# A change to a kernel

A Trainium2 kernel in Tile. Each change is traced through the code before it is run; then its result is given, and at the end why.

## The inputs

From the reference program:

~~~python
D_MODEL = 2048
BATCH = 1
SEQ = 256
DEPTH = 1
N_MEM = 256
MLSTM_WIDTH = D_MODEL // 2
MLSTM_HEADS = 4
MLSTM_HEAD_DIM = MLSTM_WIDTH // MLSTM_HEADS
MLSTM_CHUNK = 64
CONV_WIDTH = 4
ATTN_WIDTH = D_MODEL - MLSTM_WIDTH
ATTN_HEAD_DIM = 128
ATTN_HEADS = ATTN_WIDTH // ATTN_HEAD_DIM
DILATED_PATTERNS = ((128, 1), (512, 4), (2048, 16))
ATTN_BLOCK = 128
REL_BUCKETS = 32
REL_MAX_DISTANCE = 2048
XATTN_HEADS = 4
XATTN_HEAD_DIM = D_MODEL // XATTN_HEADS
FFN_HIDDEN = -(-8 * D_MODEL // (3 * 256)) * 256
DEEPNORM_ALPHA = (2 * DEPTH) ** 0.25
DEEPNORM_BETA = (8 * DEPTH) ** -0.25
LN_EPS = 1e-5
IN_SPLITS = (MLSTM_WIDTH, MLSTM_WIDTH, MLSTM_WIDTH, MLSTM_WIDTH, MLSTM_HEADS, MLSTM_HEADS,
             ATTN_WIDTH, ATTN_WIDTH, ATTN_WIDTH)
IN_WIDTH = sum(IN_SPLITS)
kernel_name = "hymba_mlstm_dilated_attn_deepnorm"
_drawn_inputs = setup_inputs
def setup_inputs(seed: int = 0) -> dict:
    key = jax.random.key(seed)
    ks = jax.random.split(key, 24)
    nrm = lambda k, shape, scale: jax.random.normal(k, shape, jnp.float32) * scale
    beta = DEEPNORM_BETA
    col_scales = (1.0, 1.0, beta, 1.0, 1.0, 1.0, 1.0, 1.0, beta)
    col_scale = jnp.concatenate([jnp.full((n,), s, jnp.float32) for n, s in zip(IN_SPLITS, col_scales)])
    x = nrm(ks[0], (BATCH, SEQ, D_MODEL), 1.0)
    mem = nrm(ks[1], (BATCH, N_MEM, D_MODEL), 1.0)
    w_in = nrm(ks[2], (DEPTH, D_MODEL, IN_WIDTH), D_MODEL ** -0.5) * col_scale
    forget_init = jnp.tile(jnp.linspace(3.0, 6.0, MLSTM_HEADS, dtype=jnp.float32)[None], (DEPTH, 1))
    gate_b = jnp.concatenate([nrm(ks[3], (DEPTH, MLSTM_HEADS), 0.1),
                              forget_init + nrm(ks[4], (DEPTH, MLSTM_HEADS), 0.1)], axis=-1)
    conv_w = nrm(ks[5], (DEPTH, CONV_WIDTH, 2 * MLSTM_WIDTH), CONV_WIDTH ** -0.5)
    conv_b = nrm(ks[6], (DEPTH, 2 * MLSTM_WIDTH), 0.02)
    mh_g = 1.0 + nrm(ks[7], (DEPTH, MLSTM_WIDTH), 0.02)
    rel_bias = nrm(ks[8], (REL_BUCKETS, ATTN_HEADS), 0.5)
    w_out = nrm(ks[9], (DEPTH, D_MODEL, D_MODEL), D_MODEL ** -0.5) * beta
    xq = nrm(ks[10], (DEPTH, D_MODEL, D_MODEL), D_MODEL ** -0.5)
    xk = nrm(ks[11], (DEPTH, D_MODEL, D_MODEL), D_MODEL ** -0.5)
    xv = nrm(ks[12], (DEPTH, D_MODEL, D_MODEL), D_MODEL ** -0.5) * beta
    xo = nrm(ks[13], (DEPTH, D_MODEL, D_MODEL), D_MODEL ** -0.5) * beta
    w1 = nrm(ks[14], (DEPTH, D_MODEL, FFN_HIDDEN), D_MODEL ** -0.5)
    w3 = nrm(ks[15], (DEPTH, D_MODEL, FFN_HIDDEN), D_MODEL ** -0.5)
    w2 = nrm(ks[16], (DEPTH, FFN_HIDDEN, D_MODEL), FFN_HIDDEN ** -0.5) * beta
    ln_g = 1.0 + nrm(ks[17], (DEPTH, 3, D_MODEL), 0.02)
    ln_b = nrm(ks[18], (DEPTH, 3, D_MODEL), 0.02)
    return {"x": x, "mem": mem, "w_in": w_in, "gate_b": gate_b, "conv_w": conv_w, "conv_b": conv_b,
            "mh_g": mh_g, "rel_bias": rel_bias, "w_out": w_out, "xq": xq, "xk": xk, "xv": xv,
            "xo": xo, "w1": w1, "w3": w3, "w2": w2, "ln_g": ln_g, "ln_b": ln_b}
def setup_inputs(seed=0):
    import zlib
    import numpy as np
    out = dict(_drawn_inputs(seed))
    spreads = {}
    factors = {'conv_b': 8.0, 'mh_g': 8.0, 'rel_bias': 3.089}
    for name, (base, spread) in spreads.items():
        noise = np.random.default_rng([zlib.crc32(name.encode()), seed]).standard_normal(out[name].shape)
        drawn = base * np.exp(spread * noise) if base else spread * noise
        out[name] = __import__('jax').numpy.asarray(drawn.astype(out[name].dtype))
    for name, factor in factors.items():
        out[name] = (out[name] * factor).astype(out[name].dtype)
    return out
~~~

## The kernel

This version passes the check below. Parts that the changes do not touch are left out, as marked.

~~~python
import math
from contextlib import ExitStack
import numpy as np
import concourse.bass as bass
import concourse.tile as tile
from concourse import mybir
from concourse._compat import with_exitstack
from concourse.masks import make_identity
F32 = mybir.dt.float32
F32R = mybir.dt.float32r
ACT = mybir.ActivationFunctionType
ALU = mybir.AluOpType
# ... lines 13 to 15 left out
P = 128
D = 2048
S = 256
KT = D // P
FFN = 5632
HT = FFN // P
MH, MD = 4, 256
AH, AD = 8, 128
XH, XD = 4, 512
BUCKETS = 32
MAX_DIST = 2048
ALPHA = 2.0 ** 0.25
EPS = 1e-5
NEG = -1.0e30
U = 2 * S - 1
W = 1024
NSLOT, RAW, SPLIT = 34, 3, 5
LAG, HEAD, POOLED, LAG2 = 6, 8, 5, 8
WARM = 2
SEVENS = (2, 4, 6, 8, 10, 13, 15, 17)
VALUES = (1, 4, 6)
# ... lines 37 to 43 stand in the diff
MIXED_O, PLAN_XO = (1, 3), ([0, 2, 4, (1,), 5, (3,), 6, 7], [0, (1,), 2, (3,), 4, 5, 6, 7])
PLAN_XV = ([0, 2, (1,), 3, (4,), 5, (6,), 7], [0, (1,), 2, (4,), 3, (6,), 5, 7])
MIX_Y, MIX_M, MIX_O, LN0, X1, REST0 = (1, 3, 6), (1, 5, 9), (0, 2, 10), 0, 2, 8
CROSS = (
    (1, 4), (2, 4), (4, 0), (4, 3), (4, 4), (5, 4), (6, 4), (7, 0), (7, 4), (9, 0), (9, 4), (10, 0), (10, 4)
)
CROSS_LAST = (
    (0, 4), (0, 4), (2, 0), (2, 4), (1, 4), (3, 3), (3, 4), (4, 0), (4, 4), (6, 0), (6, 4), (7, 0), (7, 4)
)
EARLY, GATED, TURN, MIX = 0, 1, 3, 5
REST = (0, 0, 0, 0, 1, 1, 2, 2, 3, 3, 4, 4, 5, 14, 15, 20, 21)
MIXING = (0, 0, 22)
# ... lines 56 to 59 left out
def decoder_layer(ctx: ExitStack, tc: tile.TileContext, A):
    nc = tc.nc
    V, SC, G, T = nc.vector, nc.scalar, nc.gpsimd, nc.tensor
    CONV = V
    const = ctx.enter_context(tc.tile_pool(name="const", bufs=1))
    up = ctx.enter_context(tc.tile_pool(name="up", bufs=1))
    wp = ctx.enter_context(tc.tile_pool(name="wp", bufs=SPLIT))
    small = ctx.enter_context(tc.tile_pool(name="small", bufs=4))
    pg = ctx.enter_context(tc.tile_pool(name="pg", bufs=5, space=PSUM))
    ps = ctx.enter_context(tc.tile_pool(name="ps", bufs=3, space=PSUM))
    dram = ctx.enter_context(tc.tile_pool(name="dram", bufs=1, space=DRAM))
# ... lines 71 to 78 left out
    def slot(name):
        if len(free_halves) < 3 and free_slots:
            t = big(name, F32)
            i, _ = held.pop(id(t))
            pair = {"i": i, "free": 2}
            for c in range(2):
                free_halves.append((t[:, c * 512 : (c + 1) * 512], pair))
        t, pair = free_halves.pop(0)
        pair["free"] -= 1
        held[id(t)] = (pair, t)
        return t
    def free(*tiles):
        for t in tiles:
            where, _ = held.pop(id(t))
            if isinstance(where, int):
                free_slots.append(where)
                continue
            where["free"] += 1
            if where["free"] == 2:
                free_halves[:] = [x for x in free_halves if x[1] is not where]
                free_slots.append(where["i"])
            else:
                free_halves.append((t, where))
    def bank(name):
        return pg.tile([P, 512], F32, tag="g", name=name)
    def sbank(name):
        return ps.tile([P, 512], F32, tag="s", name=name)
    def as_f32(t):
        return t.bitcast(F32)
    latest = {}
    def split(hi, lo, src):
        SC.copy(hi, src)
        latest["lo"] = V.tensor_tensor(out=lo, in0=src, in1=as_f32(hi), op=ALU.subtract).ins
    def upper_part(hi, lo, src):
        SC.copy(hi, src)
        return lambda: V.tensor_tensor(out=lo, in0=src, in1=as_f32(hi), op=ALU.subtract)
    def split_rows(src, name):
        t = big(name)
        split(t[:, :512], t[:, 512:], src)
        return t
    class Operand:
        def __init__(self, name):
            self.name, self.parts, self.mixed = name, {}, {}
# ... lines 122 to 126 left out
        def put(self, j, src):
            split(*self.views(j), src.rearrange("p (s t) -> p s t", s=2))
        def mix(self, j, src):
            d = slot(f"{self.name}d{j}")
            a11, a21, a12, a22 = (src[:, i * P : (i + 1) * P] for i in range(4))
            s1, s3, s2, s4 = (d[:, i * P : (i + 1) * P] for i in range(4))
            V.tensor_tensor(out=s1, in0=a21, in1=a22, op=ALU.subtract)
            V.tensor_tensor(out=s3, in0=a11, in1=a21, op=ALU.subtract)
            V.tensor_tensor(out=s2, in0=a11, in1=s1, op=ALU.subtract)
            V.tensor_tensor(out=s4, in0=a12, in1=s2, op=ALU.subtract)
            self.mixed[j] = split_rows(d, f"{self.name}m{j}")
            free(d)
        def mix_again(self, j):
            r = slot(f"{self.name}r{j}")
            hi, lo = (as_f32(v) for v in self.views(j))
# ... lines 142 to 144 left out
        def of_product(self, i, j, x):
            plain = {"P1": (0, 0), "P2": (1, 0), "Q4": (1, P)}
            if i in plain:
                s, a = plain[i]
                return self.get(2 * j + s, x, a, P)
            at = x * 512 + ("P5", "P7", "Q6", "P3").index(i) * P
            return self.mixed[j][:, at : at + P]
        def free(self, j):
            free(self.parts.pop(j))
            if j in self.mixed:
                free(self.mixed.pop(j))
        def get(self, kt, x, a=0, n=S):
            at = (kt % 2) * 512 + x * S + a
            return self.parts[kt // 2][:, at : at + n]
        def both(self, kt):
            return self.parts[kt // 2][:, (kt % 2) * 512 : (kt % 2 + 1) * 512]
    def loader(op, src):
        def load(j):
# ... lines 163 to 168 left out
    def fetch(src, name):
        def get(b):
            w = wp.tile([P, 2, W], F32, tag="w", name=f"{name}w{b}", bufs=RAW)
            nc.sync.dma_start(out=w, in_=src[b])
            return w
        return get
    def fetch_pair(src, name):
        def get(b):
            w = wp.tile([P, 2, W], F32, tag="w", name=f"{name}w{b}", bufs=RAW)
            for c in range(2):
                nc.sync.dma_start(
                    out=w[:, :, c * 512 : (c + 1) * 512],
                    in_=src[c][b // 2][:, b % 2].rearrange("p (s c) -> p s c", s=2),
                )
            return w
        return get
    def plain(get, b, name, kept=()):
# ... lines 186 to 191 left out
                wh = wp.tile([P, W], F32R, tag="wh", name=f"{name}h{n}")
                wl = wp.tile([P, W], F32R, tag="wl", name=f"{name}l{n}")
# ... lines 194 to 196 left out
    def weights(src, n, name, load=None):
        for b in range(n // 2):
            if load:
                load(b if n == KT else 2 * b)
            first = load is not None and b == 0
            w = wp.tile([P, 2, W], F32, tag="w", name=f"{name}w{b}", bufs=RAW)
            if first:
                for c in range(2):
                    cs = slice(c * 512, (c + 1) * 512)
                    nc.sync.dma_start(out=w[:, 0, cs], in_=src[b][:, 0, cs])
                if n < KT:
                    load(1)
                nc.sync.dma_start(out=w[:, 1], in_=src[b][:, 1])
            else:
                nc.sync.dma_start(out=w, in_=src[b])
            for i in range(2):
                at = 2 * b + i
                if load and n < KT:
                    load(at)
                wh = wp.tile([P, W], F32R, tag="wh", name=f"{name}h{at}")
                wl = wp.tile([P, W], F32R, tag="wl", name=f"{name}l{at}")
                halves = (slice(0, 512), slice(512, 1024))
                for cs in halves if first and i == 0 else (slice(0, 1024),):
                    split(wh[:, cs], wl[:, cs], w[:, i, cs])
                yield at, wh, wl
# ... lines 222 to 232 left out
    def gemm_tokens(op, src, nkt, name, load=None, last=False):
        banks = token_banks(name)
        for n, wh, wl in weights(src, nkt, name, load):
# ... lines 236 to 248 left out
        V.tensor_tensor(out=t2[:, :512], in0=t[:, :512], in1=q[:, 3], op=ALU.add)
        V.tensor_tensor(out=t2[:, 512:], in0=t2[:, :512], in1=q[:, 2], op=ALU.add)
        for to, x, n in (("P1", w[:, 0], 1), (("P2", "P3"), w[:, 1], 2), (("P5", "P7"), t, 2), (("Q6", "Q4"), t2, 2)):
            wh = wp.tile([P, W], F32R, tag="wh", name=f"{name}h{b}")
            wl = wp.tile([P, W], F32R, tag="wl", name=f"{name}l{b}")
# ... lines 254 to 258 left out
    def gemm_seven(op, get, nkt, name, plan, early, order=None, kept=range(0), last=False, leave=False, between=None):
        order = order or list(range(nkt))
        of = {i: bank(f"{name}{i}") for i in ("P2", "P3", "Q4", "E", "P1")}
        of |= {i: sbank(f"{name}{i}") for i in ("P5", "P7", "Q6")}
        banks = [[of["P2"], of["P3"]], [of["Q4"], of["E"]]]
# ... lines 264 to 269 left out
        def tile_products(m, n, wh, wl, cols=range(2)):
# ... lines 271 to 315 left out
    class Stream:
        def __init__(self, ahead):
            self.ahead, self.tiles, self.work = ahead, [], {}
        def tile(self, prepare, first, second=None):
            self.tiles.append((prepare, first, second))
            return len(self.tiles) - 1
        def at(self, t, place, f, *args):
            self.work.setdefault((t, place), []).append((f, args))
        def run(self):
            waiting = iter(self.tiles)
# ... lines 326 to 333 left out
            for t, (_, first, second) in enumerate(self.tiles):
# ... lines 335 to 346 left out
    class Group:
        turns = 0
        def __init__(self, stream, op, get, name, plan, order=None, last=False, kept=()):
            self.op, self.get, self.name, self.last, self.kept, self.behind = op, get, name, last, kept, []
            self.order = order or list(range(2 * len(plan)))
            self.begun, self.w, self.of = set(), {}, None
            self.final = [b for b in plan if isinstance(b, int)][-1]
            self.final7 = [b for b in plan if not isinstance(b, int)][-1][0]
            self.begin = len(stream.tiles)
            for step in plan:
                (self.plain if isinstance(step, int) else self.seven)(stream, step)
            self.end = len(stream.tiles) - 1
        def banks(self):
            return [[self.of[i] for i in pair] for pair in (("P2", "P3"), ("Q4", "E"))]
        def product(self, to, lhsT, rhs, end):
            if self.of is None:
# ... lines 363 to 365 left out
                self.of = {i: bank(f"{self.name}{i}") for i in names[n:] + names[:n]}
                self.of |= {i: sbank(f"{self.name}{i}") for i in ("P5", "P7", "Q6")}
            T.matmul(self.of[to], lhsT, rhs, start=to not in self.begun, stop=end)
            self.begun.add(to)
        def plain(self, stream, b):
            for i in range(2):
                n, parts = 2 * b + i, []
                def prepare(i=i, n=n, parts=parts):
                    if i == 0:
                        self.w[b] = self.get(b)
                    if n in self.kept:
                        parts += [big(f"{self.name}{x}{n}") for x in "hl"]
                    else:
                        parts += [wp.tile([P, W], F32R, tag=f"w{x}", name=f"{self.name}{x}{n}") for x in "hl"]
                    return upper_part(*parts, self.w[b][:, i])
                def products(m, cols=range(2), n=n, parts=parts):
                    wh, wl = parts
                    xh, xl = (self.op.get(self.order[n], x, m * P, P) for x in (0, 1))
                    to = (("P2", "P3"), ("Q4", "E"))[m]
                    for c in cols:
                        cs = slice(c * 512, (c + 1) * 512)
                        self.product(to[c], xh, wh[:, cs], False)
                        self.product(to[c], xh, wl[:, cs], False)
                    for c in cols:
                        self.product(to[c], xl, wh[:, c * 512 : (c + 1) * 512], n == 2 * self.final + 1)
                    if m and 1 in cols and n in self.kept:
                        free(*parts)
                    if m and n % 2 and self.last and 1 in cols:
                        self.op.free(self.order[n] // 2)
                if n in self.kept:
                    stream.tile(prepare, lambda p=products: p(0))
                    self.behind.append(lambda c, p=products: p(1, (c,)))
                else:
                    stream.tile(prepare, lambda p=products: p(0), lambda p=products: p(1))
        def seven(self, stream, step):
            (b,) = step
            j, s = self.order[2 * b] // 2, {}
            def into(parts, x, n=2):
                parts += [wp.tile([P, W], F32R, tag=f"w{i}", name=f"{self.name}{i}{b}") for i in "hl"]
                return upper_part(*(p[:, : 512 * n] for p in parts), x[:, : 512 * n])
            def one(parts):
                s["w"], s["t"] = self.get(b), big(f"{self.name}t{b}", F32)
# ... lines 408 to 424 left out
            for prepare, to in ((one, ("P1",)), (two, ("P2", "P3")), (three, ("P5", "P7")), (four, ("Q6", "Q4"))):
                parts = []
                def products(to=to, parts=parts):
                    wh, wl = parts
                    for i, k in enumerate(to):
                        cs = slice(i * 512, (i + 1) * 512)
                        xh, xl = (self.op.of_product(k, j, x) for x in (0, 1))
                        self.product(k, xh, wh[:, cs], False)
                        self.product(k, xh, wl[:, cs], False)
                        self.product(k, xl, wh[:, cs], b == self.final7 and k in ("P1", "P5", "P7", "Q6"))
                    if self.last and "Q4" in to:
                        self.op.free(j)
                t = stream.tile(lambda f=prepare, p=parts: f(p), products)
# ... lines 438 to 476 stand in the diff
            if s == 0:
                self.t[j] = slot(f"{self.name}t{j}")
                self.rows.append(slot(f"{self.name}r{j}"))
            t, r, b, cs = self.t[j], self.rows[j], self.banks[2 * j + s], slice(s * S, (s + 1) * S)
            SC.copy(t[:, cs], b[:, S:])
# ... lines 482 to 514 stand in the diff
            for m in range(2):
                at = (2 * j + s) * P
                T.transpose(pt[:, s * S + m * P : s * S + (m + 1) * P], rows[m][:, at : at + P], ident)
        return pt
    ident = const.tile([P, P], F32, tag="ident", name="ident")
    make_identity(nc, ident)
    tri = const.tile([P, P], F32, tag="tri", name="tri")
    V.memset(tri, 0.0)
    G.affine_select(
        out=tri, in_=tri, pattern=[[1, P]], compare_op=ALU.is_ge, fill=NEG, base=0, channel_multiplier=-1
    )
    idle, pw = slot("idle"), sbank("pw")
    G.memset(idle, 0.0)
    for _ in range(WARM):
        T.matmul(pw, idle[:, :P], idle, start=True, stop=True)
    free(idle)
    ones = const.tile([P, 1], F32, tag="ones", name="ones")
# ... lines 532 to 545 stand in the diff
        nc.sync.dma_start(out=line, in_=gs)
        free(oh_t, gs_t)
        rows = dram.tile([P, AH * U], F32, tag="rows", name="rows")
# ... lines 549 to 555 stand in the diff
                nc.sync.dma_start(
                    out=t[:, at : at + n],
                    in_=bass.AP(
                        rows.tensor, rows.offset + h * U + P - 1 + lo, [[AH * U - 1, P], [1, n]]
# ... lines 560 to 566 stand in the diff
            self.h, self.operands, self.pair = h, operands, pair
        def scores(self):
            q, k, self.v = self.operands()
            sc = self.sc = sbank(f"sc{self.h}")
            T.matmul(sc[:, :256], q[:, P:], k, start=True, stop=True)
            T.matmul(sc[:, 256:384], q[:, :P], k[:, :P], start=True, stop=True)
        def exponents(self):
            e = self.e = slot(f"ae{self.h}")
            V.scalar_tensor_tensor(
                out=e[:, :384], in0=self.sc[:, :384], scalar=AD ** -0.5, in1=tb[self.h][:, :384],
                op0=ALU.mult, op1=ALU.add,
            )
            st = self.st = small.tile([P, 6], F32, tag="ast", name=f"ast{self.h}")
            for i, cs in enumerate((slice(0, 256), slice(256, 384))):
                V.tensor_reduce(out=st[:, i : i + 1], in_=e[:, cs], axis=AX.X, op=ALU.max, negate=True)
                SC.activation(
                    e[:, cs], e[:, cs], ACT.Exp, bias=st[:, i : i + 1], accum_out=st[:, 2 + i : 3 + i]
                )
            free(tb[self.h])
        def weigh(self):
            e, st = self.e, self.st
            V.reciprocal(st[:, 4:6], st[:, 2:4])
            for i, cs in enumerate((slice(0, 256), slice(256, 384))):
# ... lines 590 to 592 left out
        def turn(self):
            e, pt = self.e, sbank(f"pt{self.h}")
            T.transpose(pt[:, 0:128], e[:, 256:384], ident)
            T.transpose(pt[:, 128:256], e[:, 0:128], ident)
            T.transpose(pt[:, 256:384], e[:, 128:256], ident)
            pT = self.pT = slot(f"apT{self.h}")
            SC.copy(pT[:, :384], pt[:, :384])
            free(e)
        def values(self):
            s, pT, v = self.h % 2, self.pT, self.v
            if s == 0:
                self.pair["po"] = sbank(f"po{self.h}")
            o = self.pair["po"][:, s * S : (s + 1) * S]
            T.matmul(o, v[0], pT[:, :256], start=True, stop=False)
            T.matmul(o[:, P:], v[1], pT[:, 256:384], start=False, stop=True)
# ... lines 608 to 617 left out
    class Gates:
        def products(self):
            pgate = self.pgate = sbank("pgate")
            for kt in range(KT):
                xh, xl = xT.get(kt, 0), xT.get(kt, 1)
                T.matmul(pgate[:40, :S], gw2[:, kt], xh, start=kt == 0, stop=False, skip_group_check=True)
                T.matmul(
                    pgate[:8, :S], gw2[:, kt, :8], xl, start=False, stop=kt == KT - 1, skip_group_check=True
                )
        def logs(self):
            pgate = self.pgate
            self.t = t0, t1, t2, t3, t4 = [slot(f"g{i}") for i in range(5)]
# ... lines 630 to 635 left out
            SC.copy(a, pgate[32:40, :S])
            V.scalar_tensor_tensor(
                out=self.g, in0=pgate[:8, :S], scalar=gb[:, 0:1], in1=a, op0=ALU.add, op1=ALU.add
            )
            V.scalar_tensor_tensor(out=a, in0=self.g, scalar=-1.0, in1=self.g, op0=ALU.mult, op1=ALU.min)
            SC.activation(a, a, ACT.Exp)
            SC.activation(a, a, ACT.Ln, bias=1.0)
            self.a, self.lf8 = a, lf8
        def shift(self):
            V.scalar_tensor_tensor(
                out=self.lf8, in0=self.g, scalar=0.0, in1=self.a, op0=ALU.min, op1=ALU.subtract
            )
            nc.sync.dma_start(out=self.lf, in_=self.lf8[4:8])
        def maxima(self):
            b, u, mx, em, zero = self.b, self.u, self.mx, self.em, self.zero
            V.tensor_tensor_scan(out=b, data0=self.lf, data1=zero, initial=0.0, op0=ALU.add, op1=ALU.add)
            V.tensor_tensor(out=u, in0=self.g[:MH], in1=b, op=ALU.subtract)
# ... lines 653 to 655 left out
            self.rows = big("mrows", F32)
            nc.sync.dma_start(out=self.rows, in_=bass.AP(line.tensor, line.offset, [[0, P], [1, MH * S]]))
            V.tensor_tensor(out=em, in0=b, in1=mx, op=ALU.add)
            SC.activation(em, em, ACT.Exp, scale=-1.0)
        def columns(self):
            pc = self.pgate[:, S : S + 16]
            for i, t in enumerate((self.u, self.em)):
                for m in range(2):
                    j = 2 * i + m
                    T.transpose(pc[:, j * 4 : j * 4 + 4], t[:, m * P : (m + 1) * P], ident[:MH, :MH])
# ... lines 666 to 669 left out
        def exponents(self, h):
            row, e = self.rows[:, h * S : (h + 1) * S], slot(f"me{h}")
# ... lines 672 to 676 left out
            for m, cs in enumerate((slice(0, P), slice(P, S))):
                SC.activation(e[:, cs], e[:, cs], ACT.Exp, bias=self.cols[:, m, h : h + 1])
            SC.activation(e[:, S : S + P], e[:, S : S + P], ACT.Exp, bias=self.cols[:, 0, h : h + 1])
            self.es.append(e)
            if h == MH - 1:
                free(self.rows)
# ... lines 683 to 690 left out
    class Convolved:
        def __init__(self, raw, ft, name):
            self.raw, self.ft, self.name = raw, ft, name
# ... lines 694 to 719 left out
    class Memory:
        def __init__(self, h, q, k):
            self.h, self.q, self.k = h, q, k
# ... lines 723 to 809 left out
    def load_row(src, name):
        out = []
        for c in range(4):
            t = slot(f"{name}{c}")
            nc.sync.dma_start(out=t, in_=src[c : c + 1, :].to_broadcast([P, 512]))
            out.append(t)
        return out
    def add(m, g, banks, scale=ALPHA, cols=range(2)):
        for c in cols:
            t = z[m][2 * g + c]
            V.scalar_tensor_tensor(out=t, in0=t, scalar=scale, in1=banks[m][c], op0=ALU.mult, op1=ALU.add)
    def into_z(g, scale):
        def early(of):
            u, v = slot(f"u{g}"), slot(f"v{g}")
            SC.copy(u, of["P1"])
            (z11, z12), (z21, z22) = (z[m][2 * g : 2 * g + 2] for m in range(2))
            V.scalar_tensor_tensor(out=z11, in0=z11, scalar=scale, in1=of["P1"], op0=ALU.mult, op1=ALU.add)
            V.tensor_tensor(out=u, in0=u, in1=of["Q6"], op=ALU.subtract)
            V.tensor_tensor(out=v, in0=of["P5"], in1=u, op=ALU.subtract)
            V.scalar_tensor_tensor(out=z12, in0=z12, scalar=scale, in1=v, op0=ALU.mult, op1=ALU.add)
            V.tensor_tensor(out=v, in0=v, in1=of["P7"], op=ALU.subtract)
# ... lines 831 to 835 left out
    def into_rows(rows, name):
        def early(of):
            u = slot(f"{name}u")
            for m in range(2):
                rows.append([slot(f"{name}{m}{c}") for c in range(2)])
            (r11, r12), (r21, r22) = rows
            SC.copy(r11, of["P1"])
            V.tensor_tensor(out=u, in0=r11, in1=of["Q6"], op=ALU.subtract)
            V.tensor_tensor(out=r21, in0=u, in1=of["P7"], op=ALU.add)
            V.tensor_tensor(out=r12, in0=of["P5"], in1=u, op=ALU.subtract)
            V.tensor_tensor(out=r22, in0=r12, in1=of["P7"], op=ALU.subtract)
            free(u)
        return early
    def whole(rows, banks):
        for m in range(2):
            for c in range(2):
                V.tensor_tensor(out=rows[m][c], in0=rows[m][c], in1=banks[m][c], op=ALU.add)
    class Norm:
        def __init__(self, i, name):
            self.name = name
            self.g, self.b = load_row(A["ln_g"][i], name + "g"), load_row(A["ln_b"][i], name + "b")
            self.st = [small.tile([P, 4, 6], F32, tag=f"lst{m}", name=f"{name}st{m}", bufs=2) for m in range(2)]
        def add(self, m, g, banks, stats=True, scale=ALPHA):
            add(m, g, banks, scale)
# ... lines 860 to 871 left out
        def finish(self, m, stats=False):
# ... lines 873 to 876 left out
            for c in range(4):
                t = z[m][c]
                V.scalar_tensor_tensor(out=t, in0=t, scalar=mean, in1=self.g[c], op0=ALU.subtract, op1=ALU.mult)
# ... lines 880 to 882 left out
        def bare(self, m, scales):
            for t in z[m]:
                V.tensor_scalar(
                    out=t, in0=t, scalar1=scales[0], scalar2=scales[1], op0=ALU.subtract, op1=ALU.mult
                )
        def rest(self):
# ... lines 889 to 895 left out
            self.end()
        def end(self):
            free(*self.g, *self.b)
    def turn(m, t, name):
        pt = sbank(name)
        for i in range(4):
            T.transpose(pt[:, i * P : (i + 1) * P], t[:, i * P : (i + 1) * P], ident)
        return pt
    def scaled(pt, j0, cols, name):
        y = slot(name)
        for i in range(4):
            kt = 2 * j0 + i
            SC.activation(
                y[:, i * P : (i + 1) * P], pt[:, i * P : (i + 1) * P], ACT.Identity,
                scale=cols[:, 0, kt : kt + 1], bias=cols[:, 1, kt : kt + 1],
            )
        return y
    def parts_of(op, j0, m, y):
# ... lines 914 to 937 stand in the diff
        def whole(m, c):
            r = rows[m][c]
            V.tensor_tensor(out=r, in0=r, in1=group.banks()[m][c], op=ALU.add)
        mix.at(group.first7 + EARLY, 4, lambda: into_rows(rows, f"v{i}r")(group.of))
        for m in range(2):
            for c in range(2):
                mix.at(group.end, 1 + m, whole, m, c)
        return group
    def features_group(i, last=False):
        return FeatureGroup(mix, xT, A["w_qk"][i], f"i{i}", last=last)
    def convolve(group, first, x, *starts):
        out = []
        for j, t in enumerate(starts):
            c = Convolved(lambda j=j: group.rows[j], first + 2 * j, f"{x}{j}")
            c.place(t)
            out.append(c)
        return out
    def heads(h0, qk, c, starts):
        for h, t in zip(range(h0, h0 + 4), starts):
            if h % 2 == 0:
                pair = {}
            def operands(h=h):
                j, s = h % 4 // 2, h % 2
                vs = [va[m][c][:, h % 4 * P : (h % 4 + 1) * P] for m in range(2)]
                return *(x[:, s * S : (s + 1) * S] for x in qk(j)), vs
            Head(h, operands, pair).place(t)
# ... lines 964 to 975 stand in the diff
    q0 = convolve(i4, 0, "q", i5.begin + 1, i5.begin + 4)
    v1 = rows_group(1, PLAN_V[1], vm)
    mix.at(i5.end + ATT + 2, 2, lambda: free(*va[0], *va[1]))
    v2 = rows_group(2, PLAN_V[2], gate)
    def load_gates():
        for c in range(2):
            t = slot(f"mg{c}")
            mg.append(t)
            nc.sync.dma_start(out=t, in_=A["mh_g"][c : c + 1, :].to_broadcast([P, 512]))
    def halve_gates():
        for t in mg:
            V.tensor_scalar(out=t, in0=t, scalar1=0.5, scalar2=None, op0=ALU.mult)
    def gated(m, c):
        t = gate[m][c]
        SC.activation(t, t, ACT.Tanh, scale=0.5)
        V.scalar_tensor_tensor(out=t, in0=t, scalar=1.0, in1=mg[c], op0=ALU.add, op1=ALU.mult)
    mix.at(v1.end, 3, load_gates)
    mix.at(v2.begin + 3, 3, halve_gates)
    i6, i7 = features_group(6), features_group(7, last=True)
    for c in range(2):
        for m in range(2):
            mix.at(i6.begin + c, 4, gated, m, c)
    mix.at(i6.begin + 2, 4, lambda: free(*mg))
    k0 = convolve(i5, 8, "k", v1.begin + 1, i6.begin + 1)
    for h in range(2):
        Memory(h, q0[h], k0[h]).place(i6.begin + MEM + 5 * h)
    memT, kx = Operand("mT"), Operand("kx")
    mem_raw = {}
    def fetch_mem(j):
        mem_raw[j] = slot(f"mTraw{j}")
        nc.sync.dma_start(out=mem_raw[j], in_=A["memT"][j])
# ... lines 1007 to 1010 left out
    for j in range(KT // 2):
        mix.at(i7.begin + MEMT + j, 0, fetch_mem, j)
    def keys_group(g):
        group = FeatureGroup(mix, memT, A["xk"][g], f"xk{g}", load_mem)
        def take(j):
            kx.put(2 * g + j, group.rows[j])
            free(group.rows[j])
        for j in range(2):
            mix.at(group.end + 1 + j, 4, take, j)
        return group
    xk0, xk1 = keys_group(0), keys_group(1)
    q1 = convolve(i6, 4, "q", i7.begin + 1, i7.begin + 4)
    k1 = convolve(i7, 12, "k", xk0.begin + 1, xk0.begin + 4)
    for h in range(2):
        Memory(2 + h, q1[h], k1[h]).place(xk0.begin + MEM2 + 5 * h)
    lts, lrow = const.tile([P, 4, KT], F32, tag="lt", name="lt"), []
    lt0, lt = lts[:, :2], lts[:, 2:]
    def load_norm():
        lrow.append(slot("lrow"))
        for i in range(4):
            nc.sync.dma_start(
                out=lrow[0][:KT, i * P : (i + 1) * P],
                in_=A[("ln_g", "ln_b")[i % 2]][i // 2].rearrange("c (i p) -> (c i) p", p=P),
            )
    def turn_norm():
        lp = sbank("ltp")
        for i in range(4):
            T.transpose(lp[:, i * KT : (i + 1) * KT], lrow[0][:KT, i * P : (i + 1) * P], ident[:KT, :KT])
        V.tensor_copy(lts.rearrange("p a k -> p (a k)"), lp[:, : 4 * KT])
        free(lrow[0])
    mix.at(xk0.begin, 3, load_norm)
    mix.at(xk0.begin + 3, 0, turn_norm)
    mix.at(xk1.end, 3, lambda: free(*vm[0], *vm[1], *gate[0], *gate[1]))
    mix.at(xk1.begin, 4, free_slots.append, NSLOT)
    z, norms = [[None] * 4 for _ in range(2)], {}
    def load_z():
        for m in range(2):
            for c in range(4):
# ... lines 1049 to 1051 left out
                nc.sync.dma_start(out=z[m][c], in_=A["x"][m, c])
    def start_norm(i):
        norms[i] = Norm(i, f"l{i}")
    def into_sum(group, g, scale):
        mix.at(group.first7 + EARLY, 4, lambda: into_z(g, scale)(group.of))
        if not group.kept:
            for m in range(2):
                for c in range(2):
                    mix.at(group.end, 1 + m, lambda m=m, c=c: add(m, g, group.banks(), 1.0, (c,)))
    order = list(range(8, 16)) + list(range(8))
    wo = [
        Group(mix, yT, fetch(A["w_out"][g], f"wo{g}"), f"wo{g}", PLAN_WO, order, last=g == 1) for g in range(2)
# ... lines 1064 to 1066 left out
    for t, j in zip(MIX_Y, MIXED_Y):
        mix.at(xk1.begin + t, 4, yT.mix_again, j)
    mix.at(xk1.end, 3, load_z)
    mix.at(wo[1].begin, 3, start_norm, 0)
# ... lines 1071 to 1075 left out
    for m in range(2):
        steps.append(lambda m=m: scales(m))
    for m in range(2):
        for c in range(4):
            steps.append(
                lambda m=m, c=c: V.tensor_scalar(
                    out=z[m][c], in0=z[m][c], scalar1=means[m][0], scalar2=means[m][1],
                    op0=ALU.subtract, op1=ALU.mult,
                )
            )
    for i, f in enumerate(steps):
        mix.at(xk2.begin + LN0 + i // 2, 4, f)
    vx, x1 = [[None] * 4 for _ in range(2)], Operand("x1")
    def values(g, plan):
        rows = []
        group = Group(mix, memT, fetch(A["xv"][g], f"xv{g}"), f"xv{g}", plan, last=g == 1)
# ... lines 1092 to 1105 left out
    def put_x1(j):
        pt, y = pts.pop(j), slot(f"x1y{j}")
        for s in range(2):
            cs, kt = slice(s * S, (s + 1) * S), 2 * j + s
# ... lines 1110 to 1126 left out
    class Cross:
        def __init__(self, h, group):
            self.h, self.group, self.v, self.po = h, group, [], {}
# ... lines 1130 to 1133 left out
        def scores(self):
            h = self.h
            sc = self.sc = sbank(f"xs{h}")
            for i in range(2):
                o = sc[:, i * S : (i + 1) * S]
                for n in range(4):
                    kt = 4 * h + n
# ... lines 1141 to 1178 left out
        def weights(self):
            self.pT = split_rows(self.pt, f"xpT{self.h}")
# ... lines 1181 to 1227 left out
    ln, banks = norms[1], xo[1].banks()
# ... lines 1229 to 1241 left out
        wh, wl = head[n]
        V.tensor_tensor(out=wl, in0=w0[n // 2][:, n % 2], in1=as_f32(wh), op=ALU.subtract)
# ... lines 1244 to 1326 left out
    class Hidden:
        def __init__(self, j, parts, name, rows=None):
            self.j, self.parts, self.name, self.rows, self.hs, self.pt = j, parts, name, rows, {}, {}
# ... lines 1330 to 1364 left out
    def hidden_group(g):
        plan = PLANS[g]
        rows, name = [], f"f{g}"
        group = Group(ffn, x2, fetch_pair(A["w13"][g - 2 : g], name), name, plan, last=g == n - 2)
# ... lines 1369 to 1378 left out
    def second_group(c, name, get, plan, order, scale, norm=None, last=False):
        group = Group(ffn, hT, get, name, plan, order, last)
# ... lines 1381 to 1386 left out
    for t in range(HEAD, KT):
        parts = []
        def prepare(t=t, parts=parts):
            if t % 2 == 0:
                w0[t // 2] = f0(t // 2)
            parts += [wp.tile([P, W], F32R, tag=f"w{x}", name=f"f0{x}{t}") for x in "hl"]
            return upper_part(*parts, w0[t // 2][:, t % 2])
        def products(m, t=t, parts=parts):
            token_products(x2, banks0, m, t, *parts, t == KT - 1)
# ... lines 1396 to 1408 left out
    order = list(range(2 * half, HT))
# ... lines 1410 to 1423 left out
    ln, banks = norm["l2"], final.banks()
# ... lines 1425 to 1441 left out
def _constants():
    d = S - 1 - np.arange(U)
    onehot = np.zeros((BUCKETS + 1, U), np.float32)
    onehot[_bucket(np.maximum(d, 0)), np.arange(U)] = 1.0
# ... lines 1446 to 1449 left out
    onehot[BUCKETS] = np.where(count > 0, np.log(np.maximum(count, 1)), NEG)
# ... lines 1451 to 1462 left out
def _layout(i):
    w_in = i["w_in"][0]
    wo, w1, w3 = i["w_out"][0], i["w1"][0], i["w3"][0]
    order = list(range(8, 16)) + list(range(8))
    wo = wo.reshape(KT, P, D)[order].reshape(D, D)
    conv = np.concatenate([i["conv_w"][0], i["conv_b"]], 0)
# ... lines 1469 to 1495 left out
def kernel(**inputs):
# ... lines 1497 to 1503 left out
    A = {
        k[3:]: nc.dram_tensor(k, a.shape, mybir.dt.from_np(a.dtype), kind="ExternalInput").ap()
        for k, a in arrays.items()
    }
    A["out"] = nc.dram_tensor("out", (2, 4, P, 512), F32, kind="ExternalOutput").ap()
# ... lines 1509 to 1512 left out
~~~

## The check

Each version is built for the chip and then run in the instruction-level simulator with its race detector on. The run must end, and the outputs must be finite and agree with the reference within bounds. A version can fail by a data race, a semaphore race, a deadlock, NaN or inf, wrong values, a read of memory that it has not written, or a refusal by the build. The simulator fills memory that was never written with NaN and refuses most reads of bytes that still belong to an earlier tile. Tile gives a tile its slot at its first write; tiles of one tag take their slots in the order in which the code first writes them, while other ready work may be reordered; a deadlock over slots is found when the kernel is built. The race detector takes semaphore waits and drains, with what follows from them, as order. Queue order serves between TensorE's matmuls and transposes, except in the row-tile case below; on another engine it does not order a compute instruction's write after an earlier compute instruction's read, whatever the distance. It also counts as data races, when nothing orders them, two engines on one PSUM bank and 32-partition quadrant, reads included; two matmuls from different row tiles of one tiling mode into one bank and quadrant; and two Pool instructions in which different Q7 cores both read or both write the same 16 partitions, the cores being counted from each operand's start partition. A wait on an engine's compute instruction covers its earlier compute instructions. Most reads of SBUF or PSUM bytes last written under another tensor's name are refused, padding included.

## Change 1, to the kernel above

~~~diff
--- before.py
+++ after.py
@@ -37,7 +37,7 @@
 MIXED = (2, 4, 6)
 PLANS = {g: [0, 1, (2,), 3, (4,), 5, (6,), 7] for g in range(2, FFN // 256, 2)} | {2: [0, 1, (2,), 3, (4,), 5, 6, 7]}
 PLAN_A = [0, 1, 3, (2,), (4,), 5, (6,), 7, (8,), (10,), 9, 11]
-MIXED_X, MIX_X = (2, 4, 6, 1), (0, 2, 4, 6)
+MIXED_X, MIX_X, BOTH, TABLE = (2, 4, 6, 1), (0, 1, 3, 5), 3, 3
 PLAN_V = [[0, 3, (2,), (4,), 5, (6,), (1,), 7]] + [[0, 1, (2,), 3, (4,), 5, (6,), 7]] * 2
 ATT, GATES, MEM, MEM2, MEMT = 0, 1, 3, 7, -2
 MIXED_Y, PLAN_WO = (5, 7, 1), [0, 2, (1,), (3,), 4, (5,), 6, 7]
@@ -438,39 +438,54 @@
             if b == self.final7:
                 self.first7 = t
     class FeatureGroup:
-        def __init__(self, stream, op, src, name, load=None, last=False):
-            self.name, self.rows, self.banks, self.t = name, [], [], {}
+        def __init__(self, stream, op, src, name, load=None, last=False, alone=0, own=4):
+            self.name, self.rows, self.banks, self.t, self.stream = name, [], [], {}, stream
             self.op, self.src, self.load, self.last, self.w = op, src, load, last, {}
+            self.alone, self.own = alone, own
             self.begin = len(stream.tiles)
-            for n in range(KT // 2):
-                parts = []
-                stream.tile(
-                    lambda n=n, parts=parts: self.prepare(n, parts), lambda n=n, parts=parts: self.products(n, parts)
-                )
-            self.end = len(stream.tiles) - 1
-            for j in range(2):
-                for c in range(2):
-                    stream.at(self.end, 2, self.evacuate, j, c)
+            if not alone:
+                for n in range(KT // 2):
+                    self.lay(n)
+        def lay(self, n):
+            parts = []
+            self.end = self.stream.tile(lambda: self.prepare(n, parts), lambda: self.products(n, parts))
+            if n == KT // 2 - 1:
+                for j in range(2):
+                    for c in range(2):
+                        self.stream.at(self.end, 2, self.evacuate, j, c)
         def prepare(self, n, parts):
             if self.load:
                 self.load(n)
-            if n % 2 == 0:
-                self.w[n // 2] = wp.tile([P, 2, W], F32, tag="w", name=f"{self.name}w{n // 2}", bufs=RAW)
-                nc.sync.dma_start(out=self.w[n // 2], in_=self.src[n // 2])
+            b, i = divmod(n, 2)
+            if i == 0:
+                self.w[b] = wp.tile([P, 2, W], F32, tag="w", name=f"{self.name}w{b}", bufs=RAW)
             parts += [wp.tile([P, W], F32R, tag=f"w{x}", name=f"{self.name}{x}{n}") for x in "hl"]
-            return upper_part(*parts, self.w[n // 2][:, n % 2])
+            w = self.w[b][:, i]
+            if self.load and n == 0:
+                halves = [slice(c * 512, (c + 1) * 512) for c in range(2)]
+                for cs in halves:
+                    nc.sync.dma_start(out=w[:, cs], in_=self.src[b][:, i, cs])
+                for cs in halves:
+                    split(*(x[:, cs] for x in parts), w[:, cs])
+                return lambda: None
+            if n < self.alone:
+                nc.sync.dma_start(out=w, in_=self.src[b][:, i])
+            elif i == 0:
+                nc.sync.dma_start(out=self.w[b], in_=self.src[b])
+            return upper_part(*parts, w)
         def products(self, n, parts):
             if n == 0:
-                self.banks += [bank(f"{self.name}b{f}") for f in range(4)]
-            wh, wl = parts
-            order = [(f, s) for f in range(4) for s in range(2)]
+                self.banks += [(bank if f < self.own else sbank)(f"{self.name}b{f}") for f in range(4)]
+            order = [(f, s, x) for f in range(4) for s in range(2) for x in range(2)]
             if n == 0:
-                order.sort(key=lambda x: x[1])
-            for f, s in order:
+                order.sort(key=lambda o: (o[1], o[2]))
+            for f, s, x in order:
                 kt, cs = 2 * n + s, slice(s * 512 + f * P, s * 512 + (f + 1) * P)
-                end, b = kt == KT - 1, self.banks[f]
-                T.matmul(b, wh[:, cs], self.op.both(kt), start=kt == 0, stop=end, skip_group_check=True)
-                T.matmul(b[:, :S], wl[:, cs], self.op.get(kt, 0), start=False, stop=end, skip_group_check=True)
+                end, b, w = kt == KT - 1, self.banks[f], parts[x][:, cs]
+                if x == 0:
+                    T.matmul(b, w, self.op.both(kt), start=kt == 0, stop=end, skip_group_check=True)
+                else:
+                    T.matmul(b[:, :S], w, self.op.get(kt, 0), start=False, stop=end, skip_group_check=True)
             if self.last:
                 self.op.free(n)
         def evacuate(self, j, s):
@@ -482,33 +497,6 @@
             V.tensor_tensor(out=r[:, cs], in0=b[:, :S], in1=t[:, cs], op=ALU.add)
             if s:
                 free(t)
-    def gemm_features(op, src, name, load=None, last=False):
-        banks = [bank(f"{name}b{f}") for f in range(4)]
-        for n, wh, wl in weights(src, KT // 2, name, load):
-            order = [(f, s) for f in range(4) for s in range(2)]
-            if n == 0:
-                order.sort(key=lambda x: x[1])
-            for f, s in order:
-                kt, cs = 2 * n + s, slice(s * 512 + f * P, s * 512 + (f + 1) * P)
-                end = kt == KT - 1
-                T.matmul(banks[f], wh[:, cs], op.both(kt), start=kt == 0, stop=end, skip_group_check=True)
-                T.matmul(
-                    banks[f][:, :S], wl[:, cs], op.get(kt, 0), start=False, stop=end, skip_group_check=True
-                )
-            if last:
-                op.free(n)
-        return banks
-    def features(banks, name):
-        out = []
-        for j in range(2):
-            t, r = slot(f"{name}t{j}"), slot(f"{name}r{j}")
-            for s in range(2):
-                cs = slice(s * S, (s + 1) * S)
-                SC.copy(t[:, cs], banks[2 * j + s][:, S:])
-                V.tensor_tensor(out=r[:, cs], in0=banks[2 * j + s][:, :S], in1=t[:, cs], op=ALU.add)
-            free(t)
-            out.append(r)
-        return out
     def turned(rows, j, name):
         pt = sbank(name)
         for s in range(2):
@@ -532,14 +520,18 @@
     V.memset(ones, 1.0)
     xT = Operand("xT")
     load_x = loader(xT, A["xT"])
-    def bias_table():
+    tb, table = [], {}
+    def bias_fetch():
         rb = const.tile([BUCKETS + 1, AH], F32, tag="rb", name="rb")
         nc.sync.dma_start(out=rb[:BUCKETS], in_=A["rel_bias"])
         nc.sync.dma_start(out=rb[BUCKETS:], in_=A["one"])
-        oh_t, gs_t = slot("oh"), slot("gs")
+        oh_t = slot("oh")
+        nc.sync.dma_start(out=oh_t[: BUCKETS + 1, :U], in_=A["onehot"])
+        table["rb"], table["oh"] = rb, oh_t
+    def bias_table():
+        rb, oh_t, gs_t = table["rb"], table["oh"], slot("gs")
         oh, gs = oh_t[: BUCKETS + 1, :U], gs_t[:AH, :U]
-        nc.sync.dma_start(out=oh, in_=A["onehot"])
-        pb = sbank("pb")
+        pb = bank("pb")
         T.matmul(pb[:AH, :U], rb, oh, start=True, stop=True)
         V.tensor_copy(gs, pb[:AH, :U])
         line = dram.tile([AH, U], F32, tag="line", name="line")
@@ -549,7 +541,6 @@
         nc.sync.dma_start(
             out=rows, in_=bass.AP(line.tensor, line.offset, [[0, P], [1, AH * U]])
         )
-        tb = []
         for h in range(AH):
             t = slot(f"tb{h}")
             for lo, n, at in ((0, 256, 0), (128, 128, 256)):
@@ -560,7 +551,6 @@
                     ),
                 )
             tb.append(t)
-        return tb
     yT = Operand("yT")
     class Head:
         def __init__(self, h, operands, pair):
@@ -914,24 +904,22 @@
         for j in range(2):
             hi, lo = (x[:, :, m * P : (m + 1) * P] for x in op.views(j0 + j))
             yield hi, lo, y[:, j * S : (j + 1) * S].rearrange("p (s t) -> p s t", s=2)
-    def in_features(i, load=None, last=False):
-        return features(gemm_features(xT, A["w_qk"][i], f"i{i}", load, last), f"i{i}")
-    qk0 = in_features(0, load_x)
-    tb = bias_table()
     cw = const.tile([P, 16, 5], F32, tag="cw", name="cw")
-    nc.sync.dma_start(out=cw, in_=A["conv"])
     gb = const.tile([8, 1], F32, tag="gb", name="gb")
-    nc.sync.dma_start(out=gb, in_=A["gate_b"])
     gw = const.tile([P, KT, 8], F32, tag="gw", name="gw")
-    nc.sync.dma_start(out=gw, in_=A["w_gate"])
     gw2_t = up.tile([P, 1024], F32R, tag=f"u{NSLOT}", name="gw2")
     gw2 = gw2_t[:, : KT * 40].rearrange("p (k c) -> p k c", k=KT)
     gz = slot("gwz")
     V.memset(gz, 0.0)
     V.tensor_copy(gw2[:, :, 8:32], gz.rearrange("p (k c) -> p k c", k=KT)[:, :, :24])
     free(gz)
-    SC.copy(gw2[:, :, :8], gw)
-    V.tensor_tensor(out=gw2[:, :, 32:40], in0=gw, in1=as_f32(gw2[:, :, :8]), op=ALU.subtract)
+    def fetch_constants():
+        nc.sync.dma_start(out=cw, in_=A["conv"])
+        nc.sync.dma_start(out=gb, in_=A["gate_b"])
+        nc.sync.dma_start(out=gw, in_=A["w_gate"])
+    def gate_weights():
+        SC.copy(gw2[:, :, :8], gw)
+        V.tensor_tensor(out=gw2[:, :, 32:40], in0=gw, in1=as_f32(gw2[:, :, :8]), op=ALU.subtract)
     mix, gates = Stream(4), Gates()
     def rows_group(i, plan, rows):
         group = Group(mix, xT, fetch(A["w_v"][i], f"v{i}"), f"v{i}", plan)
@@ -964,12 +952,23 @@
             if h % 2:
                 mix.at(t + 1, 2, lambda j=h % 4 // 2: free(*qk(j)))
     va, vm, gate, mg = [], [], [], []
-    i1 = features_group(1)
+    i0 = FeatureGroup(mix, xT, A["w_qk"][0], "i0", load_x, alone=4)
+    i1 = FeatureGroup(mix, xT, A["w_qk"][1], "i1", alone=4, own=1)
+    for n in range(BOTH):
+        i0.lay(n)
+        i1.lay(n)
+    for group in (i0, i1):
+        for n in range(BOTH, KT // 2):
+            group.lay(n)
     for t, j in zip(MIX_X, MIXED_X):
-        mix.at(t, 4, xT.mix_again, j)
+        mix.at(i0.end + t, 4, xT.mix_again, j)
+    mix.at(i0.end - 4, 0, bias_fetch)
+    mix.at(i0.end - 4, 0, fetch_constants)
+    mix.at(i0.end + 1, 3, gate_weights)
+    mix.at(i0.end + TABLE, 2, bias_table)
     v0 = rows_group(0, PLAN_V[0], va)
     i2, i3 = features_group(2), features_group(3)
-    heads(0, lambda j: (qk0[j], i1.rows[j]), 0, [i2.begin + ATT + 4 * h for h in range(4)])
+    heads(0, lambda j: (i0.rows[j], i1.rows[j]), 0, [i2.begin + ATT + 4 * h for h in range(4)])
     gates.place(i2.begin + GATES)
     i4, i5 = features_group(4), features_group(5)
     heads(4, lambda j: (i2.rows[j], i3.rows[j]), 1, [i4.begin + ATT + 4 * h for h in range(4)])
~~~

### Trace

1. Hunks in order.
- Constants: `MIX_X` becomes `(0, 1, 3, 5)`, and `BOTH` and `TABLE` are both 3.
- `FeatureGroup`: gains `alone`, `own`, `lay`, a new `prepare` (tag `w`, bufs 3; tags `wh`/`wl`, bufs 5) and a new `products` (tags `g` and `s`).
- `gemm_features` and `features` are removed.
- `bias_table` is split into `bias_fetch` and `bias_table`; `pb` moves from tag `s` to tag `g`; `tb` becomes an outer list.
- Constants: the DMAs of `cw`, `gb`, `gw` move into `fetch_constants`, and the writes of `gw2` from `gw` into `gate_weights`.
- Stream: `i0` and `i1` are interleaved in `mix`, and `mix_again`, the fetches and the table are placed relative to `i0.end`.

2. Tile numbering. With `BOTH = 3`, tiles 0..5 are i0n0, i1n0, i0n1, i1n1, i0n2, i1n2. Tiles 6..10 are i0 n=3..7, and tiles 11..15 are i1 n=3..7. So `i0.end` = 10 and `i1.end` = 15, both set by the last `lay`. The evacuations sit at (10, 2) and (15, 2), and v0 begins at tile 16.

3. PSUM. Do eight banks suffice? i0 takes four `g` banks. i1 with `own=1` takes one `g` bank (f = 0) and three `s` banks (f = 1, 2, 3), which gives 5 of 5 and 3 of 3. `pw` was in `s`; its only accessors are the warm-up matmuls, so it is released before i1b1..3 are all written. `pb` is the sixth `g` tile in code order, written at tile 13. i0's banks are released by `SC.copy` and `V.tensor_tensor` at (10, 2). `V.tensor_copy(gs, pb...)` then releases `pb` before v0 needs five `g` banks. No cycle is visible. On collisions, the evacuation's `V` read of a bank needs `t`, which the `SC` read wrote, so the two reads of one bank are ordered.

4. Matmul order in `products`. For n = 0 the sort key is (s, x): first the four `x == 0` matmuls with s = 0 (kt = 0, `start=True`, all 512 columns of each bank), then the four `wl` ones with `start=False` on `[:, :S]`. Each bank is started before it is accumulated. At n = 7, s = 1 gives kt = 15 and `stop`. For n > 0 the order per f and s is hi then lo, as in the old loop. This closes.

5. xT. i1n0 uses parts[0], which i0's `prepare` for n = 0 loaded through `self.load(n)` one tile earlier. In general `load(n)` precedes both uses, including n = 7 at tile 10. `mix_again` for pairs 2, 4, 6, 1 runs at tiles 10, 11, 13, 15, after every `load`, and `of_product` is first reached inside v0. Closed by the order of `prepare` calls.

6. Raw weights of i0 and i1, with `alone=4`.
- i0n0 has a load: two DMAs of 512 columns into `w[:, 0]`, two splits, return.
- i0n1: 1 < 4, so a DMA into half 1 of `w[0]`. n = 2 and n = 3 likewise fill both halves of `w[1]`.
- n = 4 and n = 6: `elif i == 0` loads the whole tile.
- i1 has no load, so n = 0 takes the `n < self.alone` branch.

Every half is written. The first-write order in tag `w` is A0, B0, A1, B1, A2, A3, B2, B3. B1 stays live through tile 11 while A2 and A3 pass through the other two slots: A2 takes B0's and A3 takes A1's, released by i0n3. Three slots suffice.

7. Does the new early return suit every other caller of `prepare`? `features_group` passes no load and `alone=0`: even n loads the whole tile, odd n reads half 1. That is sound. But `keys_group` calls `FeatureGroup(mix, memT, A["xk"][g], f"xk{g}", load_mem)`. The fifth positional argument is `load`, so `load` is set, while `alone` keeps its default of 0. By hand for xk0:
- n = 0: b, i = 0, 0. `w` tile 0 is made. `self.load and n == 0` holds, so the DMAs fill `w[:, 0:512]` and `w[:, 512:1024]` of half 0 only, the two splits run, and `return lambda: None` skips the whole-tile DMA.
- n = 1: b, i = 0, 1. No new tile. `if n < self.alone` is 1 < 0, false. `elif i == 0` is false. No DMA is issued. `upper_part(*parts, w)` then runs `SC.copy(hi, src)` with src = `self.w[0][:, 1]`.

Who writes `self.w[0][:, 1]`? Before the change, `nc.sync.dma_start(out=self.w[n // 2], in_=self.src[n // 2])` at n = 0 wrote both halves. After it, no printed line does.

8. Could an unprinted line write them? `self.w` belongs to the group, and the tile is created in `prepare`, which is wholly printed. `load_mem` is left out in part, but it is passed only `n` and is defined before the group exists, so it serves `memT`. The deferred function for n = 0 is `lambda: None`. The read is therefore of bytes that nobody wrote under that tile's name. Tag `w` has three slots already used by i0 through i7, so the 4 KiB per partition of half 1 still belongs to an earlier tile. xk1 repeats the same gap at its n = 1. xk0 n = 2, 4, 6 take `elif i == 0` and are sound.

9. Bias table. rb and oh are fetched at (6, 0) and read at (13, 2). `oh_t[: BUCKETS + 1, :U]` is 33 by 511 and is written in full; rb's rows 0..31 and 32 are both written. `pb[:AH, :U]` is written by the matmul before the `V` copy. `tb` has eight entries by tile 13, before `heads` reads `tb[self.h]` from `i2.begin` on. Closed by `tb.append(t)`.

10. Gate weights. `gw2[:, :, 8:32]` is written at the start; `gw` is fetched at tile 6; columns 0..7 and 32..39 are written at (11, 3); `Gates` is placed at `i2.begin + GATES`, well after 15. `cw` and `gb` are likewise fetched at tile 6. Legal engines throughout: ScalarE and VectorE on SBUF.

11. Stream's loop is left out in part, so how it uses a `prepare` result cannot be seen; a callable is returned in every case.

12. Weighing. The interleaving, banks and table moves close on the printed lines. The gap in step 7 does not depend on schedule: xk0's second K-pair reads a weight half that no DMA fills. The Trainium skill does not say how such a read behaves on the chip, but the check refuses most reads of another tile's bytes. Nothing earlier in the run was found faulty, so the forecast is that the run is refused at xk0 n = 1 as a read of stale or unwritten memory.

Verdict before the run: it reads memory that it has not written, or goes out of bounds (chance of passing: 3 in 100).

### Result

The version read memory that it had not written, or went out of bounds.

~~~text
RuntimeError: Attempt to read data for sbuf tensor xk0w0_3007 (id: 431) accessed memory that's potentially conflicting with
  - i7w1_2778 (line 461, id: 403)
~~~

## Trying a fix

Step 7 found it: xk0's n = 1 reads half 1 of xk0w0_3007, which no DMA filled. Line 461 and id 403 belong to i7w1_2778, the tile three before it in tag w with RAW = 3. Limiting the early branch to groups with alone set also mends xk1.

~~~diff
--- before.py
+++ after.py
@@ -462,5 +462,5 @@
             parts += [wp.tile([P, W], F32R, tag=f"w{x}", name=f"{self.name}{x}{n}") for x in "hl"]
             w = self.w[b][:, i]
-            if self.load and n == 0:
+            if self.load and self.alone and n == 0:
                 halves = [slice(c * 512, (c + 1) * 512) for c in range(2)]
                 for cs in halves:
~~~

With alone = 0, n = 0 of xk0 and xk1 now falls to the elif branch, which fills both halves of the raw tile, and upper_part is returned as before the change. Group i0 has alone = 4 and keeps its split loads. No tile, bank or slot is added. What remains is a wrong value, or a race in the interleaved groups or moved table, that the refusal hid; the printed lines show neither. Chance of passing: 90 in 100.

The patched version passed the check.

The pass confirms that the patch cures the fault: the keys groups fetch the whole raw tile again, as before the change, and `i0` keeps its early split. It gives up only the first load in halves for the keys groups. The interleaving and the moved table passed along with it, but no run tested them alone, and the patched version was not run on a chip.

## Why change 1 failed

The rule is the check's: most reads of bytes last written under another tensor's name are refused, and the `SC.copy` of `self.w[0][:, 1]` is one of them. In the kernel before the change, the DMA at even n, `nc.sync.dma_start(out=self.w[n // 2], in_=self.src[n // 2])`, took no account of `load` and filled both halves, so the odd read was covered in each group. By the code, a chip would, at n = 1 of `xk0`, multiply `memT` by stale `i7` weights and give wrong cross-attention keys (not run).

The trace in hindsight. The forecast before the change was run was right. Step 7 decided it, by running `prepare` for `xk0` at n = 0 and n = 1, and step 8 foresaw that the bytes would be an earlier tile's. Step 6's order "A0, B0, A1, B1, A2, A3, B2, B3" recounts correctly, with A2 taking B0's slot and A3 taking A1's. Step 8 calls `load_mem` "left out in part", but no line of its definition is printed; only its use in `keys_group` is. Steps 10 and 11 touched left-out lines: the placing of the gates and the loop of `Stream.run`. Step 3's "No cycle is visible" is settled as far as the build goes, since a program was made and ran to the message. The patched version passed, which settles the bank sharing, the bias table and the gate weights for the simulator only.

To carry over. When a shared loader gains a branch that fetches only part of a tile, run it for every caller's argument values, including those outside the diff, and confirm that every part of the remainder that is read has been fetched before that read.
